# A change to a kernel

A Trainium2 kernel in raw Bass for eight cores. Each change is traced through the code before it is run; then its result is given, and at the end why.

## The reference

~~~python
import math
import jax, jax.numpy as jnp
from jax import lax
import numpy as np
D_MODEL = 1024
BATCH = 8
SEQ = 2048
DEPTH = 4
DEC_BATCH = 128
DEC_SEQ = 8
PAST_LEN = 16384
PAGE_SIZE = 128
N_MIXERS = 2
POOL_WINDOWS = (2, 4, 8, 16)
POOL_GROUPS = len(POOL_WINDOWS)
POOL_GW = D_MODEL // POOL_GROUPS
POOL_MAXW = max(POOL_WINDOWS)
POOL_BUF = POOL_MAXW - 1
GLA_HEADS = 4
GLA_DK = D_MODEL // 2
GLA_DV = D_MODEL
GLA_DKH = GLA_DK // GLA_HEADS
GLA_DVH = GLA_DV // GLA_HEADS
GLA_GATE_RANK = 16
GLA_GATE_TEMP = 16.0
GLA_CHUNK = 32
GLA_IN = 2 * GLA_DK + 2 * GLA_DV + GLA_GATE_RANK
D_FF = ((8 * D_MODEL + 3 * 256 - 1) // (3 * 256)) * 256
N_POOL_LAYERS = (DEPTH + 1) // 2
N_GLA_LAYERS = DEPTH // 2
EPS = 1e-6
kernel_name = "pool_gla_hybrid_decoder_step"
def rmsnorm(x, g):
    xf = x.astype(jnp.float32)
    y = xf * lax.rsqrt(jnp.mean(xf * xf, axis=-1, keepdims=True) + EPS)
    return y.astype(x.dtype) * g
def swiglu(h, w1, w3, w2):
    return (jax.nn.silu(h @ w1) * (h @ w3)) @ w2
def pool_mixer(u, ctx, pos, w_pool, scale):
    B, T, D = u.shape
    ext = jnp.concatenate([jnp.zeros((B, 1, D), u.dtype), ctx.astype(u.dtype), u], axis=1)
    cs = jnp.cumsum(ext.astype(jnp.float32), axis=1)
    lag = jnp.concatenate(
        [cs[:, POOL_MAXW - w:POOL_MAXW - w + T, g * POOL_GW:(g + 1) * POOL_GW]
         for g, w in enumerate(POOL_WINDOWS)], axis=-1)
    sums = (cs[:, POOL_MAXW:] - lag).reshape(B, T, POOL_GROUPS, POOL_GW)
    wins = jnp.array(POOL_WINDOWS, dtype=jnp.int32)
    counts = jnp.minimum(pos[:, None] + 1, wins[None, :]).astype(jnp.float32)
    pooled = sums / counts[None, :, :, None]
    diff = (pooled - u.astype(jnp.float32).reshape(B, T, POOL_GROUPS, POOL_GW)).astype(u.dtype)
    y = jnp.einsum('btgc,gcd->btgd', diff, w_pool).reshape(B, T, D) * scale
    new_ctx = ext[:, -POOL_BUF:]
    return y, new_ctx
def gla_recurrence(q, k, v, log_a, S0):
    B, T, H, _ = q.shape
    C = min(GLA_CHUNK, T)
    n = -(-T // C)
    pad = n * C - T
    def prep(t):
        t = jnp.pad(t.astype(jnp.float32), ((0, 0), (0, pad), (0, 0), (0, 0)))
        return t.reshape(B, n, C, H, t.shape[-1]).transpose(1, 0, 3, 2, 4)
    qs, ks, vs, gs = prep(q), prep(k), prep(v), prep(log_a)
    mask = jnp.tril(jnp.ones((C, C), dtype=bool))[:, :, None]
    def step(S, inp):
        qc, kc, vc, gc = inp
        b = jnp.cumsum(gc, axis=2)
        diff = b[:, :, :, None, :] - b[:, :, None, :, :]
        decay = jnp.exp(jnp.where(mask, diff, -jnp.inf))
        A = jnp.einsum('bhid,bhjd,bhijd->bhij', qc, kc, decay)
        o = jnp.einsum('bhij,bhjv->bhiv', A, vc) + jnp.einsum('bhid,bhdv->bhiv', qc * jnp.exp(b), S)
        b_last = b[:, :, -1:, :]
        S_new = jnp.exp(b_last[:, :, 0, :, None]) * S + jnp.einsum('bhjd,bhjv->bhdv', kc * jnp.exp(b_last - b), vc)
        return S_new, o
    S_fin, os_ = lax.scan(step, S0.astype(jnp.float32), (qs, ks, vs, gs))
    o = os_.transpose(1, 0, 3, 2, 4).reshape(B, n * C, H, -1)[:, :T]
    return o, S_fin
def gla_mixer(u, S0, w_in, w_a2, b_a, norm_w, w_o):
    B, T, _ = u.shape
    proj = u @ w_in
    q = proj[..., :GLA_DK].reshape(B, T, GLA_HEADS, GLA_DKH) * (GLA_DKH ** -0.5)
    k = proj[..., GLA_DK:2 * GLA_DK].reshape(B, T, GLA_HEADS, GLA_DKH)
    v = proj[..., 2 * GLA_DK:2 * GLA_DK + GLA_DV].reshape(B, T, GLA_HEADS, GLA_DVH)
    r = proj[..., 2 * GLA_DK + GLA_DV:2 * GLA_DK + 2 * GLA_DV]
    a_low = proj[..., 2 * GLA_DK + 2 * GLA_DV:]
    log_a = (jax.nn.log_sigmoid((a_low @ w_a2 + b_a).astype(jnp.float32)) / GLA_GATE_TEMP)
    log_a = log_a.reshape(B, T, GLA_HEADS, GLA_DKH)
    o, S = gla_recurrence(q, k, v, log_a, S0)
    o = o * lax.rsqrt(jnp.mean(o * o, axis=-1, keepdims=True) + EPS)
    o = o.astype(u.dtype) * norm_w.reshape(GLA_HEADS, GLA_DVH)
    o = o.reshape(B, T, GLA_DV) * jax.nn.silu(r)
    return o @ w_o, S.astype(S0.dtype)
def trunk(x, pool_ctx, gla_S, pos, norm_mix, norm_ffn, norm_final, pool_w, pool_scale,
          gla_w_in, gla_w_a2, gla_b_a, gla_norm, gla_w_o, ffn_w1, ffn_w3, ffn_w2):
    new_pool, new_gla = [], []
    for i in range(DEPTH):
        h = rmsnorm(x, norm_mix[i])
        j = i // N_MIXERS
        if i % N_MIXERS == 0:
            y, c = pool_mixer(h, pool_ctx[j], pos, pool_w[j], pool_scale[j])
            new_pool.append(c)
        else:
            y, S = gla_mixer(h, gla_S[j], gla_w_in[j], gla_w_a2[j], gla_b_a[j], gla_norm[j], gla_w_o[j])
            new_gla.append(S)
        x = x + y
        x = x + swiglu(rmsnorm(x, norm_ffn[i]), ffn_w1[i], ffn_w3[i], ffn_w2[i])
    return rmsnorm(x, norm_final), jnp.stack(new_pool), jnp.stack(new_gla)
def setup_inputs(seed: int = 0) -> dict:
    key = jax.random.key(seed)
    ks = jax.random.split(key, 20)
    f32 = jnp.float32
    nrm = lambda k, shape, s: jax.random.normal(k, shape, f32) * s
    return {
        "x_prompt": nrm(ks[0], (BATCH, SEQ, D_MODEL), 1.0),
        "x_sample": nrm(ks[1], (DEC_BATCH, DEC_SEQ, D_MODEL), 1.0),
        "state_pool": nrm(ks[2], (N_POOL_LAYERS, DEC_BATCH, POOL_BUF, D_MODEL), 1.0),
        "state_gla": nrm(ks[3], (N_GLA_LAYERS, DEC_BATCH, GLA_HEADS, GLA_DKH, GLA_DVH), 0.3),
        "norm_mix": 1.0 + nrm(ks[4], (DEPTH, D_MODEL), 0.02),
        "norm_ffn": 1.0 + nrm(ks[5], (DEPTH, D_MODEL), 0.02),
        "norm_final": 1.0 + nrm(ks[6], (D_MODEL,), 0.02),
        "pool_w": nrm(ks[7], (N_POOL_LAYERS, POOL_GROUPS, POOL_GW, POOL_GW), POOL_GW ** -0.5),
        "pool_scale": 1.0 + nrm(ks[8], (N_POOL_LAYERS, D_MODEL), 0.1),
        "gla_w_in": nrm(ks[9], (N_GLA_LAYERS, D_MODEL, GLA_IN), D_MODEL ** -0.5),
        "gla_w_a2": nrm(ks[10], (N_GLA_LAYERS, GLA_GATE_RANK, GLA_DK), GLA_GATE_RANK ** -0.5),
        "gla_b_a": nrm(ks[11], (N_GLA_LAYERS, GLA_DK), 0.1),
        "gla_norm": 1.0 + nrm(ks[12], (N_GLA_LAYERS, GLA_DV), 0.02),
        "gla_w_o": nrm(ks[13], (N_GLA_LAYERS, GLA_DV, D_MODEL), GLA_DV ** -0.5),
        "ffn_w1": nrm(ks[14], (DEPTH, D_MODEL, D_FF), D_MODEL ** -0.5),
        "ffn_w3": nrm(ks[15], (DEPTH, D_MODEL, D_FF), D_MODEL ** -0.5),
        "ffn_w2": nrm(ks[16], (DEPTH, D_FF, D_MODEL), D_FF ** -0.5),
    }
def reference(x_prompt, x_sample, state_pool, state_gla, norm_mix, norm_ffn, norm_final, pool_w, pool_scale,
              gla_w_in, gla_w_a2, gla_b_a, gla_norm, gla_w_o, ffn_w1, ffn_w3, ffn_w2):
    B, T = x_prompt.shape[0], x_prompt.shape[1]
    Bs, Ts = x_sample.shape[0], x_sample.shape[1]
    pos_prompt = jnp.arange(T, dtype=jnp.int32)
    pos_sample = PAST_LEN + jnp.arange(Ts, dtype=jnp.int32)
    pool0 = jnp.zeros((N_POOL_LAYERS, B, POOL_BUF, D_MODEL), x_prompt.dtype)
    gla0 = jnp.zeros((N_GLA_LAYERS, B, GLA_HEADS, GLA_DKH, GLA_DVH), jnp.float32)
    y_prompt, new_pool_prompt, new_gla_prompt = trunk(
        x_prompt, pool0, gla0, pos_prompt, norm_mix, norm_ffn, norm_final, pool_w, pool_scale,
        gla_w_in, gla_w_a2, gla_b_a, gla_norm, gla_w_o, ffn_w1, ffn_w3, ffn_w2)
    y_sample, new_pool_sample, new_gla_sample = trunk(
        x_sample, state_pool, state_gla, pos_sample, norm_mix, norm_ffn, norm_final, pool_w, pool_scale,
        gla_w_in, gla_w_a2, gla_b_a, gla_norm, gla_w_o, ffn_w1, ffn_w3, ffn_w2)
    return (y_prompt, y_sample, new_pool_prompt, new_gla_prompt, new_pool_sample, new_gla_sample)
~~~

## The kernel

This version passes the check below. Parts that the changes do not touch are left out, as marked.

~~~python
import contextlib
import collections
import numpy as np
import concourse.bass as bass
import concourse.mybir as mybir
from concourse.bass_utils import run_bass_kernel_spmd
F32 = mybir.dt.float32
BF16 = mybir.dt.bfloat16
AF = mybir.ActivationFunctionType
ALU = mybir.AluOpType
D = 1024
NC8 = 8
NCH = 8
# ... lines 14 to 16 left out
NT = SEQ + NSS * TS
# ... lines 18 to 21 left out
STS = [(0, 512), (512, 512), (1024, 512), (1536, 512), (2048, 128)]
SAMPLE = 4
# ... lines 24 to 27 left out
V_MIX = 0
# ... lines 29 to 33 left out
C_ID = 0
# ... lines 35 to 37 left out
C_IC = 400
NCONST = 460
# ... lines 40 to 42 left out
class Prog:
# ... lines 44 to 51 left out
        self.at = {e: 0.0 for e in self.ENGS}
# ... lines 53 to 57 left out
    def regions(ap):
# ... lines 59 to 77 left out
        if inner_s != 1 or nouter > 64:
            hi = f0 + sum((c - 1) * abs(s) for s, c in free) + 1
# ... lines 80 to 86 left out
        return ap.tensor.name.startswith("ps")
# ... lines 88 to 95 left out
        for lo, hi in ranges:
# ... lines 97 to 113 left out
    def add(self, eng, fn, reads=(), writes=(), is_dma=False, extra=(), took=0.3):
# ... lines 115 to 203 left out
    def finalize(self, nc, stack):
# ... lines 205 to 242 left out
        for ins in allins:
# ... lines 244 to 259 left out
            for k, (sem, val, d) in need_d.items():
# ... lines 261 to 263 left out
                ins.waits.append((sem, val))
# ... lines 265 to 268 left out
            for d in sorted(need_e.values(), key=lambda x: -x.uid):
                if known[d.eng] >= d.semval:
                    continue
                ins.waits.append((self.esem[d.eng], d.semval))
# ... lines 273 to 301 left out
class Step:
    __slots__ = ("fn", "need", "give", "urgent", "lane", "seq", "cells")
    def __init__(self, fn, need=(), give=(), urgent=False, lane=0):
        self.fn = fn
        self.urgent = urgent
        self.need = tuple(need)
        self.give = tuple(give)
        self.lane = lane
        self.seq = None
        self.cells = None
# ... lines 312 to 322 left out
class Ring:
# ... lines 324 to 334 left out
    def pump(self, most=None):
# ... lines 336 to 338 left out
        while most != 0 and self.free and self.todo:
            s = self.free.popleft()
            key, load = self.todo.popleft()
            self.held[key] = (s, load(s))
            most = most - 1 if most is not None else None
    def view(self, key):
        if self.still and key not in self.held:
            load = [f for k, f in self.todo if k == key][0]
# ... lines 347 to 351 left out
    def done(self, key):
        if self.still:
            return
        s, _ = self.held.pop(key)
# ... lines 356 to 360 left out
        for _ in range(k):
# ... lines 362 to 371 left out
def merge(P, banks, rings, counts, main, groups, slack, behind):
# ... lines 373 to 408 left out
    while True:
# ... lines 410 to 423 left out
        if heads:
# ... lines 425 to 429 left out
            if pick is None:
# ... lines 431 to 435 left out
                if cand:
                    t, _, s = min(cand)
# ... lines 438 to 446 left out
def build_program():
# ... lines 448 to 474 left out
    with stack:
        def sb(name, shape, dt):
            return stack.enter_context(nc.sbuf_tensor(name, list(shape), dt))
        xT = sb("xT", [128, NCH, NT], F32)
        hT = sb("hT", [128, NCH, NT], BF16)
# ... lines 480 to 485 left out
        cst = sb("cst", [128, NCONST], F32)
        smk = sb("smk", [128, NSCAN], BF16)
        idb = sb("idb", [128, 128], BF16)
# ... lines 489 to 498 left out
        class Area:
            def __init__(self, at):
                self.at = at
            def take(self, nbytes):
                r = self.at
                self.at += (nbytes + 127) // 128 * 128
                assert self.at <= ARENA_BYTES, self.at
                return r
            def f(self, n):
                o = self.take(4 * n)
                return arena[:, o // 4: o // 4 + n]
            def b(self, n):
                o = self.take(2 * n)
                return arena_b[:, o // 2: o // 2 + n]
# ... lines 513 to 519 left out
        def mm(out, lhsT, rhs, start=True, stop=True):
            k = many(rhs) * (4 if rhs.dtype == F32 else 1)
            return P.add("pe", lambda e: e.matmul(out, lhsT, rhs, start=start, stop=stop),
                         reads=[lhsT, rhs], writes=[out], took=max(k, 128) / 2400.0 + 0.003)
# ... lines 524 to 539 left out
        def tt(eng, out, in0, in1, op):
            return P.add(eng, lambda e: e.tensor_tensor(out, in0, in1, op), reads=[in0, in1], writes=[out],
                         took=dve_us(many(out)))
# ... lines 543 to 546 left out
        def stt(out, in0, scalar, in1, op0, op1):
            reads = [in0, in1] + ([] if isinstance(scalar, (int, float)) else [scalar])
            return P.add("dve", lambda e: e.scalar_tensor_tensor(out, in0, scalar, in1, op0, op1),
                         reads=reads, writes=[out], took=dve_us(many(out)) + 0.03)
        def scan(out, data0, data1, initial, op0, op1):
            reads = [data0, data1] + ([] if isinstance(initial, (int, float)) else [initial])
            return P.add("dve", lambda e: e.tensor_tensor_scan(out, data0, data1, initial, op0, op1),
                         reads=reads, writes=[out], took=dve_us(2 * many(out)))
        def cp(eng, out, in_):
            if eng == "act":
                return act(out, in_, AF.Copy)
            return P.add(eng, lambda e: e.tensor_copy(out, in_), reads=[in_], writes=[out], took=dve_us(many(out)))
        def memset(eng, out, val):
            return P.add(eng, lambda e: e.memset(out, val), writes=[out], took=dve_us(many(out)))
        def dma(q, out, in_):
            k = 1
            for _, c in list(out.ap):
                k *= c
            return P.add(q, lambda e: e.dma_start(out=out, in_=in_), reads=[in_], writes=[out], is_dma=True,
                         took=k * 4 / 220e3)
        def vcol(base, idx):
            return vecs[:, base + idx: base + idx + 1]
        dma("act", cst[:, 0:128], consts_d[:, 0:128])
        dma("act", vecs[:, :], vecs_d)
        dma("act", cst[:, 128:NCONST], consts_d[:, 128:NCONST])
        dma("pool", smk[:, :], scanm_d)
        ident = cst[:, C_ID:C_ID + 128]
        cp("dve", idb[:, :], ident)
# ... lines 575 to 577 left out
        ts1("dve", gnh, gnh, 0.5, ALU.mult)
        for j in range(2):
            ps2 = vecs[:, V_PSC + j * 8:V_PSC + j * 8 + 2]
            ts1("dve", ps2, ps2, 0.5, ALU.mult)
        fring = Ring(P, [s[:, :] for s in fslots])
        gring = Ring(P, [s[:, :] for s in gslots])
        def blocks_of(p):
            sizes = (6, 6, 6, 4) if p == 8 else (6, 8, 8)
            return [(sum(sizes[:i]), g) for i, g in enumerate(sizes)]
        def plan_ffn(p, l):
# ... lines 588 to 591 left out
            def rows(c0, g, m):
                def load(s):
                    v = s[:, 0:g * 256].rearrange("p (k n) -> p k n", k=g)
                    dma("pool", v, w2[l][c0 * 128:(c0 + g) * 128, m * 128:(m + 2) * 128]
                        .rearrange("(k p) n -> p k n", p=128))
                    return v
                return load
            def wide(c0, i):
                def load(s):
                    v = s.rearrange("p (k n) -> p k n", k=2)
                    dma("pool", v, w2[l][(c0 + 2 * i) * 128:(c0 + 2 * i + 2) * 128, :]
                        .rearrange("(k p) n -> p k n", p=128))
                    return v
                return load
            for bi, (c0, g) in enumerate(blocks_of(p)):
                for pr in range(g // 2):
                    fring.plan((p, bi, "w1", pr), cols(w1, c0 + 2 * pr))
                    fring.plan((p, bi, "w3", pr), cols(w3, c0 + 2 * pr))
                if p == 8 and bi == 3:
                    for i in range(g // 2):
                        fring.plan((p, bi, "w2", i), wide(c0, i))
                    continue
                for mp in range(4):
                    fring.plan((p, bi, "w2", mp), rows(c0, g, 2 * mp))
        def plan_gla(p, j):
            wi = w_in[j].rearrange("(k p) n -> p k n", p=128)
            def qk(h):
                def load(s):
                    v = s.rearrange("p (a k n) -> p a k n", a=2, k=8)
                    for a in range(2):
                        dma("pool", v[:, a], wi[:, :, a * 512 + h * 128:a * 512 + (h + 1) * 128])
                    return v
                return load
            def vr(h, base):
                def load(s):
                    v = s.rearrange("p (k n) -> p k n", k=8)
                    dma("pool", v, wi[:, :, base + h * 256:base + (h + 1) * 256])
                    return v
                return load
            def wo(h):
                def load(s):
                    v = s.rearrange("p (k n) -> p k n", k=2)
                    dma("pool", v, w_o[j][h * 256:(h + 1) * 256, :].rearrange("(k p) n -> p k n", p=128))
                    return v
                return load
            for h in range(4):
                gring.plan((p, h, "qk"), qk(h))
                gring.plan((p, h, "v"), vr(h, 1024))
                gring.plan((p, h, "r"), vr(h, 2048))
                gring.plan((p, h, "o"), wo(h))
        def plan_pool(j):
            def load(s):
                v = s.rearrange("p (g k n) -> p g k n", g=4, k=2)
                dma("pool", v, pool_w[j].rearrange("g (k p) n -> p g k n", p=128))
                return v
            gring.plan(("pw", j), load)
        rsn = Count()
        counts = [rsn]
        def norm_stat_steps(t, got, need=(), lane=0, pair=True):
            t0, n = STS[t]
            def sq(c):
                act(hT[:, c:c + 2, t0:t0 + n], xT[:, c:c + 2, t0:t0 + n], AF.Square, scale=1.0 / 32.0)
            def ones(cs):
                for c in cs:
                    mm(got["b"][:, 0:n], onesb[:, :], hT[:, c, t0:t0 + n], start=(c == 0),
                       stop=(c == (3 if pair else NCH - 1)))
# ... lines 658 to 664 stand in the diff
            def s3():
                if pair:
                    got["b"] = banks.get()
                ones(range(0, 4) if pair else range(4, 8))
                rs = rstd[rsn.next() % 2 if lane == 0 else lane % 2]
                act(rs[:, 0:n], got["b"][:, 0:n], AF.Ln, bias=EPS)
                act(rs[:, 0:n], rs[:, 0:n], AF.Exp, scale=-0.5)
                banks.put(got["b"])
                got["rs"] = rs
            return [Step(lambda c=c: sq(c), [("xm",) + k[1:] + (c + 1,) for k in need], lane=lane) for c in (0, 2, 4, 6)] + [
                Step(s2, lane=lane), Step(s3, lane=lane)]
        def weave(body, tail):
            at = len(body) - 4
            out = body[:at + 2]
            for i in range(2):
                out += [tail[i], body[at + 2 + i]]
            return out + tail[2:]
        def norm_steps(t, gbase, need=(), give=(), lane=0, pair=True):
            t0, n = STS[t]
            got = {"rs": rstd[0]}
            def apply(cs):
                for c in cs:
                    stt(hT[:, c, t0:t0 + n], xT[:, c, t0:t0 + n], vcol(gbase, c), got["rs"][:, 0:n],
                        ALU.mult, ALU.mult)
            return norm_stat_steps(t, got, need, lane, pair) + [
                Step(lambda: apply(range(0, 4)), urgent=True, lane=lane),
                Step(lambda: apply(range(4, 8)), give=give, urgent=True, lane=lane)]
        def ffn_steps(p, l, half, tanh):
            tiles = HALVES[half]
            steps = []
            nth = Count()
            counts.append(nth)
            def ab(bi, c0, pr, jj, t, last):
                t0, n = STS[t]
                j = 2 * pr + jj
                cs = slice(jj * 128, (jj + 1) * 128)
                st = {}
                def s1():
                    W1 = fring.view((p, bi, "w1", pr))
                    a = st["a"] = banks.get()
                    for k in range(NCH):
                        mm(a[:, 0:n], W1[:, k, cs], hT[:, k, t0:t0 + n], start=(k == 0), stop=(k == NCH - 1))
                    th = st["th"] = fth[nth.next() % 2]
                    if tanh:
                        act(th[:, 0:n], a[:, 0:n], AF.Tanh, scale=0.5)
                    else:
                        act(th[:, 0:n], a[:, 0:n], AF.Silu)
                        banks.put(a)
                    if last:
                        fring.done((p, bi, "w1", pr))
                def s2():
                    W3 = fring.view((p, bi, "w3", pr))
                    b = banks.get()
                    th = st["th"]
                    if tanh:
                        stt(th[:, 0:n], th[:, 0:n], 1.0, st["a"][:, 0:n], ALU.add, ALU.mult)
                        banks.put(st["a"])
                    for k in range(NCH):
                        mm(b[:, 0:n], W3[:, k, cs], hT[:, k, t0:t0 + n], start=(k == 0), stop=(k == NCH - 1))
                    tt("dve", gb[:, j, HCOL[t]:HCOL[t] + n], th[:, 0:n], b[:, 0:n], ALU.mult)
                    banks.put(b)
                    if last:
                        fring.done((p, bi, "w3", pr))
                need = [("fn", l, t)] if bi == 0 and j == 0 else []
                return [Step(s1, need), Step(s2)]
            def yy(bi, g, m, t, last, give):
                t0, n = STS[t]
                wide = p == 8 and bi == 3
                def s():
                    py = banks.get()
                    ms = slice((m % 2) * 128, (m % 2 + 1) * 128)
                    for j in range(g):
# ... lines 737 to 740 left out
                        mm(py[:, 0:n], wt, gb[:, j, HCOL[t]:HCOL[t] + n], start=(j == 0), stop=(j == g - 1))
                    x = xT[:, m, t0:t0 + n]
                    if tanh:
                        stt(x, py[:, 0:n], 0.5, x, ALU.mult, ALU.add)
                    else:
                        tt("dve", x, py[:, 0:n], x, ALU.add)
                    banks.put(py)
                    if last and wide:
                        if m == NCH - 1:
# ... lines 750 to 753 left out
                return Step(s, give=give)
            blocks = blocks_of(p)
            for bi, (c0, g) in enumerate(blocks):
                final = bi == len(blocks) - 1
                abs_ = {(pr, t): [x for jj in range(2) for x in ab(bi, c0, pr, jj, t, t == tiles[-1] and jj == 1)]
                        for pr in range(g // 2) for t in tiles}
                ys = {(m, t): yy(bi, g, m, t, t == tiles[-1] and (m % 2 == 1),
                                 ([("xm", l, t, m)] + [("x", l, t)] * (m == NCH - 1)) if final else ())
                      for m in range(NCH) for t in tiles}
                if p == 8 and final:
                    for t in tiles:
                        for pr in range(g // 2):
                            steps += abs_[pr, t]
                        steps += [ys[m, t] for m in range(NCH)]
                    continue
                if p == 1 and bi == 0:
                    for t in (0, 1):
                        for pr in range(g // 2):
                            steps += abs_[pr, t]
                        steps += [ys[m, t] for m in range(NCH)]
                    for pr in range(g // 2):
                        steps += abs_[pr, SAMPLE]
                    steps += [ys[m, SAMPLE] for m in range(NCH)]
                    continue
                if bi == 0:
                    order = [(pr, t) for t in tiles for pr in range(g // 2)]
                else:
                    order = [(pr, t) for pr in range(g // 2) for t in tiles]
                for o_ in order:
                    steps += abs_[o_]
                if final:
                    steps += [ys[m, t] for t in tiles for m in range(NCH)]
                else:
# ... lines 787 to 846 stand in the diff
            def grp(g):
                def s():
                    PW = gring.view(("pw", j))
                    for m in range(2):
                        pb = banks.get()
                        for k in range(2):
                            mm(pb[:, 0:n], PW[:, g, k, m * 128:(m + 1) * 128], hT[:, 2 * g + k, t0:t0 + n],
                               start=(k == 0), stop=(k == 1))
                        c = 2 * g + m
                        stt(xT[:, c, t0:t0 + n], pb[:, 0:n], vcol(V_PSC + j * 8, c), xT[:, c, t0:t0 + n],
                            ALU.mult, ALU.add)
                        banks.put(pb)
                return s
            return [Step(grp(g)) for g in range(4)]
        ebn = Count()
        counts.append(ebn)
        def pool_prompt_steps(l, si, need=(), pair=True):
            j = l // 2
            t0, n = STS[si]
            got = {}
            def chunk(c):
                def s():
# ... lines 869 to 899 stand in the diff
            si = SAMPLE
            t0, n = STS[si]
            got = {}
            ES = ESF[:, 16:384].rearrange("p (b n) -> p b n", b=16)
            SW3 = SWN[:, :].rearrange("p (b n) -> p b n", b=16)
            def s0():
                for part, (r0, nr) in enumerate([(0, 128), (128, 112)]):
                    dma("sp", STG[part][0:nr, :], sp_in[j].rearrange("b r d -> (b r) d")[r0:r0 + nr, :])
                dma("sp", nps[j][:, 0:7, :], sp_in[j][:, 8:15, :])
                memset("dve", ESF[:, 0:16], 0.0)
            def ctx(c):
                def s():
                    pc = banks.get()
                    for part, (r0, nr) in enumerate([(0, 128), (128, 112)]):
                        mm(pc[:, r0:r0 + nr], STG[part][0:nr, c * 128:(c + 1) * 128], ident[0:nr, 0:nr])
                    cp("act", ES[:, :, 0:15], pc[:, 0:240].rearrange("p (b r) -> p b r", b=16))
                    banks.put(pc)
                return s
            def chunk(c):
# ... lines 919 to 926 stand in the diff
                        return
                    scan(SWN[:, :], ESF[:, 16:384], ESF[:, 16 - w:384 - w], 0.0, ALU.add, ALU.subtract)
                    stt(hT[:, c, t0:t0 + n].rearrange("p (b t) -> p b t", b=16), SW3[:, :, 15:23], 1.0 / w,
                        ES[:, :, 15:23], ALU.mult, ALU.subtract)
                return s
            def turn(c):
                def s():
                    if c % 4 == 0:
                        got["u"] = banks.get()
                    mm(got["u"][:, (c % 4) * 128:(c % 4 + 1) * 128], USc[:, :], ident)
                    if c % 4 == 3:
                        got["u%d" % (c // 4)] = got["u"]
                return s
            def outs():
                for half in range(2):
                    cp("act", STG[0][:, half * 512:(half + 1) * 512], got["u%d" % half][:, :])
                    banks.put(got["u%d" % half])
                for b in range(NSS):
                    dma("sp", nps[j][b, 7:15, :], STG[0][b * 8:(b + 1) * 8, :])
            steps = [Step(s0, urgent=True)] + norm_stat_steps(si, got, need, pair=pair)
            for c in range(NCH):
                steps += [Step(ctx(c)), Step(chunk(c), urgent=True), Step(turn(c))]
            return steps + pool_mm_steps(j, si) + [Step(outs)]
        def pool_out(j):
            def outp():
# ... lines 952 to 958 stand in the diff
                gring.done(("pw", j))
            return Step(outp)
        def pool_steps(l, half):
            steps = []
            for t in HALVES[half]:
                need = [("x", l - 1, t)] if l > 0 else []
                pair = l + half > 0
                ns = norm_steps(t, V_FFN + l * 8, give=[("fn", l, t)], pair=pair)
                if t == SAMPLE:
                    steps += pool_sample_steps(l, need, pair) + ns
                else:
                    steps += weave(pool_prompt_steps(l, t, need, pair), ns)
            if half == 1:
                steps.append(pool_out(l // 2))
            return steps
        GA = Area(0)
        Ust = GA.f(1024).rearrange("p (h n) -> p h n", h=4)
        ec = GA.f(64).rearrange("p (h t n) -> p h t n", h=4, t=4)
        ecs = GA.f(16)
        e1 = GA.f(512)
        Ep = GA.f(512)
        qtb = [GA.b(512) for _ in range(2)]
        kt = GA.b(512)
# ... lines 982 to 987 left out
        tmpf_o = [GA.take(2048) for _ in range(2)]
        tmpf = [arena[:, o // 4:o // 4 + 512] for o in tmpf_o]
        Sbf = GA.b(1280).rearrange("p (t n) -> p t n", t=5)
        S0f = [GA.f(512).rearrange("p (b n) -> p b n", b=2) for _ in range(3)]
        S0b = [GA.b(512).rearrange("p (b n) -> p b n", b=2) for _ in range(4)]
# ... lines 993 to 995 left out
        def gla_steps(p, l, half):
            j = l // 2
            tiles = HALVES[half]
# ... lines 999 to 1004 left out
            if half == 0:
                steps.append(Step(gate_w, urgent=True, lane=2))
            def alow(t):
                t0, n = STS[t]
                def s():
                    pb = banks.get()
                    for k in range(NCH):
                        mm(pb[0:16, 0:n], WAL[:, k, :], hT[:, k, t0:t0 + n], start=(k == 0), stop=(k == NCH - 1))
                    cp("act", AL[0:16, HCOL[t]:HCOL[t] + n], pb[0:16, 0:n])
                    banks.put(pb)
                return Step(s, lane=2)
            for t in tiles:
                steps += norm_steps(t, V_MIX + l * 8, need=[("x", l - 1, t)], lane=2) + [alow(t)]
            units = [(h, t) for h in range(4) for t in tiles]
            def unit(i):
                h, t = units[i]
                t0, n = STS[t]
                nt = n // 128
                smp = t == SAMPLE
                tg0 = t0 // 128
                first, lastu = t in (0, 2), t == tiles[-1]
                qt = qtb[i % 2]
                mask = cst[:, C_MASK_S:C_MASK_S + 128] if smp else cst[:, C_MASK_P:C_MASK_P + 128]
# ... lines 1028 to 1034 left out
                def g1a():
                    X = B["X"] = banks.get()
                    mm(X[:, 0:n], WA[0:17, h * 128:(h + 1) * 128], AL[0:17, HCOL[t]:HCOL[t] + n])
# ... lines 1038 to 1041 left out
                def g2():
                    scan(e1[:, 0:n], sm, e1[:, 0:n], 0.0, ALU.mult, ALU.add)
                    act(Ep[:, 0:n], e1[:, 0:n], AF.Exp, scale=-1.0 / 16.0)
                    act(e1[:, 0:n], e1[:, 0:n], AF.Exp, scale=1.0 / 16.0)
                    if smp:
                        cp("dve", ecs[:, :], Ep[:, 7:128:8])
                    else:
                        cp("dve", ec[:, h, t, :], Ep[:, 127:512:128])
                def q():
                    b = banks.get()
                    for k in range(NCH):
                        mm(b[:, 0:n], W("qk")[:, 0, k, :], hT[:, k, t0:t0 + n], start=(k == 0), stop=(k == NCH - 1))
                    stt(qt[:, 0:n], b[:, 0:n], scale_q, Ep[:, 0:n], ALU.mult, ALU.mult)
                    banks.put(b)
                def k_():
                    b = banks.get()
                    for k in range(NCH):
                        mm(b[:, 0:n], W("qk")[:, 1, k, :], hT[:, k, t0:t0 + n], start=(k == 0), stop=(k == NCH - 1))
                    tt("dve", kt[:, 0:n], b[:, 0:n], e1[:, 0:n], ALU.mult)
                    banks.put(b)
                    drop("qk")
                def r(c):
                    def s():
                        b = banks.get()
                        for k in range(NCH):
                            mm(b[:, 0:n], W("r")[:, k, c * 128:(c + 1) * 128], hT[:, k, t0:t0 + n],
# ... lines 1068 to 1166 left out
                    def f():
                        for e in es:
                            for i_ in range(2):
                                b_ = 2 * e + i_
                                for c in range(2):
                                    mm(B["O"][c][:, b_ * 8:b_ * 8 + 8], S0b[e % 4][:, i_, c * 128:(c + 1) * 128],
                                       qt[:, b_ * 8:b_ * 8 + 8], start=False, stop=(b_ == NSS - 1))
                            if e < 4:
                                s0b_load(e + 4)
                        if es[-1] == 7:
                            osq()
                    return f
                def eighth(e):
                    def f():
                        Sf = S0f[e % 3]
                        q_ = e // 2
                        Db = banks.get()
                        mm(Db[:, :], khs[32 * q_:32 * q_ + 32, :], vm[32 * q_:32 * q_ + 32, (e % 2) * 2:(e % 2) * 2 + 2, :])
                        tt("dve", Sf, Sf, Db[:, :].rearrange("p (b n) -> p b n", b=2), ALU.add)
                        banks.put(Db)
                        for i_ in range(2):
                            b_ = 2 * e + i_
                            act(Sf[:, i_, :], Sf[:, i_, :], AF.Copy, scale=ecs[:, b_:b_ + 1])
                        dma("sp", ngs[j][2 * e:2 * e + 2, h].rearrange("b d v -> d b v"), Sf)
                        if e + 3 < 8:
                            s0f_load(e + 3)
# ... lines 1193 to 1234 left out
            for i in range(len(U) + 1):
# ... lines 1236 to 1256 left out
                st(Bu.get("g"), urgent=True, lane=BA)
# ... lines 1258 to 1266 left out
                if Bu and Bu["h"] == 3:
                    ns = norm_steps(Bu["t"], V_FFN + l * 8, give=[("fn", l, Bu["t"])], lane=BA)
                    steps.append(ns[0])
# ... lines 1270 to 1274 left out
                st(N.get("g2"), urgent=True, lane=PR)
# ... lines 1276 to 1279 left out
        FA = Area(0)
        ystg = [FA.f(1024) for _ in range(6)]
        dg = FA.f(1024).rearrange("p (c n) -> p c n", c=8)
        rst = [FA.f(32) for _ in range(2)]
        def final_steps(half):
            steps = []
            def gains():
                for c in range(NCH):
                    ts1("dve", dg[:, c, :], ident, vcol(V_FIN, c), ALU.mult)
            if half == 0:
                steps.append(Step(gains))
            def tile(t):
                t0, n = STS[t]
                nt = n // 128
                rs = rst[t % 2]
                got = {}
                def sq(c):
                    act(hT[:, c:c + 2, t0:t0 + n], xT[:, c:c + 2, t0:t0 + n], AF.Square, scale=1.0 / 32.0)
                def stat():
                    b = banks.get()
                    for x in range(nt):
                        for c in range(NCH):
                            mm(b[:, x * 8:x * 8 + 8], hT[:, c, t0 + x * 128:t0 + (x + 1) * 128], onesb[:, 0:8],
                               start=(c == 0), stop=(c == NCH - 1))
                    act(rs[:, 0:nt * 8], b[:, 0:nt * 8], AF.Ln, bias=EPS)
                    act(rs[:, 0:nt * 8], rs[:, 0:nt * 8], AF.Exp, scale=-0.5)
                    banks.put(b)
                def turn(i):
                    x, hf = i // 2, i % 2
                    def s():
                        pb = got[i] = banks.get()
                        for cc in range(4):
                            c = hf * 4 + cc
                            mm(pb[:, cc * 128:(cc + 1) * 128], xT[:, c, t0 + x * 128:t0 + (x + 1) * 128], dg[:, c, :])
                    return s
                def out(i):
                    x, hf = i // 2, i % 2
                    tg = t0 // 128 + x
                    def s():
                        st = ystg[tg % 6]
                        o_ = st[:, hf * 512:(hf + 1) * 512]
                        if hf == 0:
                            act(o_, got[i][:, :], AF.Copy, scale=rs[:, x * 8:x * 8 + 1])
                        else:
                            ts1("dve", o_, got[i][:, :], rs[:, x * 8:x * 8 + 1], ALU.mult)
                            dma("sp", y_out[tg * 128:(tg + 1) * 128, :], st)
                        banks.put(got[i])
                    return s
                early = 6 if t == 3 else 0
                for c in (0, 2, 4, 6):
                    steps.append(Step(lambda c=c: sq(c), [("xm", 3, t, c + 1)]))
                steps.extend(Step(turn(i)) for i in range(early))
                steps.append(Step(stat))
                for i in range(2 * nt):
                    if i >= early:
                        steps.append(Step(turn(i)))
                    steps.append(Step(out(i)))
                    if i == early - 1:
                        steps.extend(Step(turn(k)) for k in range(early, 2 * nt))
                        early = 2 * nt
            for t in HALVES[half]:
                tile(t)
            return steps
        plan_pool(0)
        plan_gla(2, 0)
        plan_gla(3, 0)
        plan_pool(1)
        plan_gla(6, 1)
        plan_gla(7, 1)
        for p in range(1, 9):
            plan_ffn(p, (p - 1) // 2)
        gring.pump(1)
        gring.lend(fring, 4)
        def pump_all():
            if not fring.still:
                fring.pump()
                gring.pump()
        main = [[] for _ in range(10)]
        side = [[] for _ in range(10)]
        for p in range(1, 9):
            main[p] = ffn_steps(p, (p - 1) // 2, (p - 1) % 2, p in (2, 3, 6, 7))
        for p in range(0, 8):
            l, half = p // 2, p % 2
# ... lines 1363 to 1369 stand in the diff
                for c in range(NCH):
                    side[p] += p0[6 + c:7 + c] + more[c * per:(c + 1) * per]
                side[p] += [Step(pump_all, urgent=True)] + p0[14:] + p1[6:]
                side[p] += input_steps(SAMPLE) + p2[:1] + p2[1:]
                continue
            side[p] += pool_steps(l, half) if l % 2 == 0 else gla_steps(p, l, half)
        side[8] = final_steps(0)
        side[9] = final_steps(1)
        flat = [x for m in main for x in m]
        groups = [side[0] + side[1], side[2] + side[3], side[4] + side[5], side[6] + side[7], side[8] + side[9]]
        merge(P, banks, [fring, gring], counts, flat, groups, 0.15, BEHIND)
        P.finalize(nc, stack)
        with nc.Block() as block:
            @block.tensor
            def _(e):
                P.emit("pe", e)
            @block.scalar
            def _(e):
                P.emit("act", e)
            @block.vector
            def _(e):
                P.emit("dve", e)
            @block.gpsimd
            def _(e):
                P.emit("pool", e)
            @block.sync
            def _(e):
                P.emit("sp", e, final=True)
    return nc, P
def _make_consts():
# ... lines 1400 to 1408 left out
    for g in range(4):
        w = 2 << g
        t = np.arange(15)
        c[:, C_IC + g * 15:C_IC + (g + 1) * 15] = (1.0 / np.minimum(t + 1, w)).astype(np.float32)[None, :]
# ... lines 1413 to 1418 left out
def _colvec(v):
    v = np.asarray(v, np.float32).reshape(-1, NCH, 128)
    return np.ascontiguousarray(v.transpose(2, 0, 1).reshape(128, -1))
_CACHE = {}
def kernel(x_prompt, x_sample, state_pool, state_gla, norm_mix, norm_ffn, norm_final, pool_w, pool_scale,
# ... lines 1424 to 1428 left out
    nc, _ = _CACHE["nc"]
# ... lines 1430 to 1438 left out
    for c in range(NC8):
# ... lines 1440 to 1444 left out
        in_maps.append(m)
# ... lines 1446 to 1455 left out
~~~

## The check

Each version is built for the chip and then run in the instruction-level simulator with its race detector on. The run must end, and the outputs must be finite and agree with the reference within bounds. A version can fail by a data race, a semaphore race, a deadlock, NaN or inf, wrong values, a read of memory that it has not written, or a refusal by the build. The simulator fills memory that was never written with NaN and refuses most reads of bytes that still belong to an earlier tile.

## Change 1, to the kernel above

~~~diff
--- before.py
+++ after.py
@@ -658,7 +658,7 @@
             def s2():
                 if pair:
                     lo, hi = hT[:, 0:4, t0:t0 + n], hT[:, 4:8, t0:t0 + n]
-                    tt("pool", lo, lo, hi, ALU.add)
+                    tt("dve", lo, lo, hi, ALU.add)
                     return
                 got["b"] = banks.get()
                 ones(range(0, 4))
@@ -787,60 +787,38 @@
                     steps += [ys[m, t] for m in range(NCH) for t in tiles]
             return steps
         PA = Area(0)
-        EB = [PA.f(528) for _ in range(4)]
-        WB = [PA.f(512) for _ in range(2)]
-        HAL = PA.f(128).rearrange("p (c n) -> p c n", c=8)
-        WL = PA.f(8)
+        EC = PA.f(8 * 544).rearrange("p (c n) -> p c n", c=8)
+        WB = [PA.f(528) for _ in range(2)]
         T15 = PA.f(15)
         STG = [PA.f(1024) for _ in range(2)]
         ESF = PA.f(384)
         SWN = PA.f(368)
         USc = PA.f(128)
-        IA = Area(PA.at)
-        iobuf = STG
-        ihi = [IA.b(1024) for _ in range(2)]
-        ilo = [IA.b(1024) for _ in range(2)]
         IF = Area(PA.at)
-        iobuf4 = STG + [IF.f(1024) for _ in range(2)]
+        iobuf = STG + [IF.f(1024)]
         def input_steps(si):
             t0, n = STS[si]
             steps = []
-            plain = True
             def one(t):
-                io, hi, lo = iobuf[t % 2], ihi[t % 2], ilo[t % 2]
-                if plain:
-                    io = iobuf4[t % 4]
-                def s1():
+                io = iobuf[t % 3]
+                def load():
                     dma("sp", io, xin[t * 128:(t + 1) * 128, :])
-                def conv():
-                    cp("act", hi[:, :], io[:, :])
-                    tt("dve", lo[:, :], io[:, :], hi[:, :], ALU.subtract)
-                def s2():
+                def turn():
                     for half in range(2):
                         pb = banks.get()
                         for cc in range(4):
                             c = half * 4 + cc
-                            if plain:
-                                mm(pb[:, cc * 128:(cc + 1) * 128], io[:, c * 128:(c + 1) * 128], ident)
-                                continue
-                            mm(pb[:, cc * 128:(cc + 1) * 128], hi[:, c * 128:(c + 1) * 128], idb[:, :],
-                               start=True, stop=False)
-                            mm(pb[:, cc * 128:(cc + 1) * 128], lo[:, c * 128:(c + 1) * 128], idb[:, :],
-                               start=False, stop=True)
-                        cp("act" if half == 0 or plain else "dve", xT[:, half * 4:half * 4 + 4, t * 128:(t + 1) * 128],
+                            mm(pb[:, cc * 128:(cc + 1) * 128], io[:, c * 128:(c + 1) * 128], ident)
+                        cp("act", xT[:, half * 4:half * 4 + 4, t * 128:(t + 1) * 128],
                            pb[:, :].rearrange("p (c n) -> p c n", c=4))
                         banks.put(pb)
-                return s1, s2, conv
+                return Step(load, urgent=True), Step(turn)
             pairs = [one(t) for t in range(t0 // 128, (t0 + n) // 128)]
-            ahead = 3 if plain else 2
-            for pr in pairs[:ahead]:
-                steps.append(Step(pr[0], urgent=True))
-            for i, (_, s2, conv) in enumerate(pairs):
-                if not plain:
-                    steps.append(Step(conv))
-                if i + ahead < len(pairs):
-                    steps.append(Step(pairs[i + ahead][0], urgent=True))
-                steps.append(Step(s2))
+            steps += [p[0] for p in pairs[:2]]
+            for i, (_, turn) in enumerate(pairs):
+                if i + 2 < len(pairs):
+                    steps.append(pairs[i + 2][0])
+                steps.append(turn)
             return steps
         def pool_mm_steps(j, t):
             t0, n = STS[t]
@@ -869,31 +847,28 @@
                     w = 2 << (c // 2)
                     rs = got["rs"]
                     en = ebn.next()
-                    Eb = EB[en % 4]
+                    Eb = EC[:, c, :]
                     Wb = WB[en % 2]
-                    if si == 0:
-                        memset("pool", Eb[:, 0:16], 0.0)
-                    else:
-                        cp("pool", Eb[:, 0:16], HAL[:, c, :])
-                    stt(Eb[:, 16:16 + n], xT[:, c, t0:t0 + n], vcol(V_MIX + l * 8, c), rs[:, 0:n],
+                    lo = 33 - w
+                    stt(Eb[:, 32:32 + n], xT[:, c, t0:t0 + n], vcol(V_MIX + l * 8, c), rs[:, 0:n],
                         ALU.mult, ALU.mult)
-                    cp("pool", HAL[:, c, :], Eb[:, n:n + 16])
                     if w == 2:
                         if si == 0:
-                            cp("dve", Eb[:, 15:16], Eb[:, 16:17])
-                        tt("dve", hT[:, c, t0:t0 + n], Eb[:, 15:15 + n], Eb[:, 16:16 + n], ALU.subtract)
-                        return
-                    scan(Wb[:, 0:n], Eb[:, 16:16 + n], Eb[:, 16 - w:16 - w + n],
-                         0.0 if si == 0 else WL[:, c:c + 1], ALU.add, ALU.subtract)
+                            cp("dve", Eb[:, 31:32], Eb[:, 32:33])
+                        tt("dve", hT[:, c, t0:t0 + n], Eb[:, 31:31 + n], Eb[:, 32:32 + n], ALU.subtract)
+                    else:
+                        scan(Wb[:, 0:n + w - 1], Eb[:, lo:32 + n], Eb[:, lo - w:32 + n - w], 0.0, ALU.add, ALU.subtract)
+                        stt(hT[:, c, t0:t0 + n], Wb[:, w - 1:w - 1 + n], 1.0 / w, Eb[:, 32:32 + n], ALU.mult, ALU.subtract)
+                    if si == 0 and w > 2:
+                        g = c // 2
+                        tt("dve", T15[:, :], Wb[:, w - 1:w + 14], cst[:, C_IC + g * 15:C_IC + (g + 1) * 15], ALU.mult)
+                        tt("dve", hT[:, c, 0:15], T15[:, :], Eb[:, 32:47], ALU.subtract)
                     if si < 3:
-                        cp("pool", WL[:, c:c + 1], Wb[:, n - 1:n])
-                    stt(hT[:, c, t0:t0 + n], Wb[:, 0:n], 1.0 / w, Eb[:, 16:16 + n], ALU.mult, ALU.subtract)
-                    if si == 0:
-                        g = c // 2
-                        tt("dve", T15[:, :], Wb[:, 0:15], cst[:, C_IC + g * 15:C_IC + (g + 1) * 15], ALU.mult)
-                        tt("dve", hT[:, c, 0:15], T15[:, :], Eb[:, 16:31], ALU.subtract)
+                        cp("pool", Eb[:, 32 - w:32], Eb[:, n + 32 - w:n + 32])
                 return s
-            return (norm_stat_steps(si, got, need, pair=pair) + [Step(chunk(c), urgent=True) for c in range(NCH)]
+            def clean():
+                memset("dve", EC[:, :, 0:32], 0.0)
+            return ([Step(clean)] * (si == 0) + norm_stat_steps(si, got, need, pair=pair) + [Step(chunk(c), urgent=True) for c in range(NCH)]
                     + pool_mm_steps(j, si))
         def pool_sample_steps(l, need=(), pair=True):
             j = l // 2
@@ -919,8 +894,9 @@
                 def s():
                     w = 2 << (c // 2)
                     rs = got["rs"]
-                    stt(USc[:, :], xT[:, c, t0:t0 + n], vcol(V_MIX + l * 8, c), rs[:, 0:n], ALU.mult, ALU.mult)
-                    cp("pool", ES[:, :, 15:23], USc[:, :].rearrange("p (b t) -> p b t", b=16))
+                    stt(ES[:, :, 15:23], xT[:, c, t0:t0 + n].rearrange("p (b t) -> p b t", b=16), vcol(V_MIX + l * 8, c),
+                        rs[:, 0:n].rearrange("p (b t) -> p b t", b=16), ALU.mult, ALU.mult)
+                    cp("act", USc[:, :].rearrange("p (b t) -> p b t", b=16), ES[:, :, 15:23])
                     if w == 2:
                         tt("dve", hT[:, c, t0:t0 + n].rearrange("p (b t) -> p b t", b=16), ES[:, :, 14:22],
                            ES[:, :, 15:23], ALU.subtract)
@@ -952,7 +928,7 @@
                 for half in range(2):
                     pb = banks.get()
                     for cc in range(4):
-                        mm(pb[0:15, cc * 128:(cc + 1) * 128], HAL[:, half * 4 + cc, 1:16], ident)
+                        mm(pb[0:15, cc * 128:(cc + 1) * 128], EC[:, half * 4 + cc, 529:544], ident)
                     cp("act", STG[1][0:15, half * 512:(half + 1) * 512], pb[0:15, :])
                     banks.put(pb)
                 dma("sp", npp[j], STG[1][0:15, :])
@@ -1363,7 +1339,8 @@
             if p == 0:
                 ps = pool_steps(0, 0)
                 each = 6 + NCH + 4 + 8
-                p0, p1, p2 = ps[:each], ps[each:2 * each], ps[2 * each:]
+                p0, p1, p2 = ps[1:each + 1], ps[each + 1:2 * each + 1], ps[2 * each + 1:]
+                side[p].append(ps[0])
                 side[p] += input_steps(0) + p0[:6] + input_steps(1) + p1[:6]
                 more = [s for si in (2, 3) for s in input_steps(si)]
                 per = (len(more) + 7) // 8
~~~

### Trace

1. Hunks in order.
 - `s2`: the pair add over `hT` moves from pool to dve.
 - Area `PA`: `EB`, `HAL` and `WL` go. `EC` [128, 8, 544] fp32 arrives, `WB` grows to 528 columns, and `ihi`/`ilo` and one input buffer go.
 - `input_steps`: three buffers instead of four, two loads ahead, only the plain path.
 - `pool_prompt_steps.chunk`: data now sits at column 32 of `EC[:, c, :]`. The scan starts at `lo = 33 - w` with initial 0.0, and the halo is copied inside `EC`. A `clean` memset step is added for `si == 0`.
 - `pool_sample_steps.chunk`: the stt writes `ES` directly, and `USc` is copied from it on act.
 - `pool_out`: reads `EC[..., 529:544]`.
 - Phase 0 slicing: `ps[0]` is peeled off.

2. Is the moved add legal? `lo` and `hi` are both bf16 SBUF operands starting at partition 0, so no quadrants differ. `tt` declares its reads and writes, and the four later `ones` matmuls read columns that the add declares as written. Closed.

3. Space. Before, the four `EB` take 2176 each after padding (8704), `WB` 4096, `HAL` 512 and `WL` 128, or 13440. After, `EC` is 8 * 544 * 4 = 17408 and two `WB` of 2112 pad to 2176 each, or 21760. `T15` 128, `STG` 8192, `ESF` 1536, `SWN` 1536 and `USc` 512 add 11904, so `PA.at` = 33664. One extra input buffer brings it to 37760, against 33536 at the old peak. `ARENA_BYTES` and part of `GA` are left out, so no total against the limit can be formed. The growth is 4224 bytes.

4. Input ring. With `t % 3` and two loads ahead, pair 0 issues the load of t=2 before turn 0, and pair 1 issues the load of t=3 into buffer 0 after turn 0 was recorded. The next tile's first load, t=4, uses buffer 1, whose reader, turn 1, is recorded earlier. Each dma declares its destination as written, and the matmuls declare their reads. Does the sample tile t=16 (16 % 3 = 1) use `STG[1]` against `pool_sample_steps`? Both go through `P.add` with those regions. Closed on the printed declarations; the body of `add` is left out.

5. Phase 0 slicing. A prompt tile has 6 norm-stat steps, 8 chunks, 4 matmul groups and 8 tail steps, so `each` = 26. With `clean`, tile 0's list has 27. `weave` computes `at = len(body) - 4`, so the leading entry stays at index 0. `ps[0]` is `clean`, `p0 = ps[1:27]`, `p1 = ps[27:53]`, and the rest is the sample. The slices are right. Layer 2 keeps `clean` at the head of its list.

6. Are all bytes of `EC` written before they are read? `clean` zeroes columns 0..31 of all eight chunks. The stt writes 32..543. For w=16 the scan reads from `lo - w` = 1 and from `lo` = 17. `pool_out` reads 529..543, written by tile 3's stt. Output length is n + w - 1 = 527, inside 528. Both scan inputs have length 527: 544 - 17 and 528 - 1. No unwritten read and no bound passed.

7. Sample chunk. `ES[:, :, 15:23]` is [128, 16, 8], which matches the rearranged `xT` and `rs`. Columns 0..14 come from `ctx`, and `ESF[:, 0:16]` is zeroed. `USc` on act reads what the stt wrote, with both declared. Values are the same as before.

8. Scan arithmetic, tile 0, w=4. The operator order is state = (state + data0) - data1, as the gate scan's mult/add use shows. `lo` = 29; data0 starts at column 29 and data1 at column 25. Output i is the sum of E[29..29+i] minus the sum of E[25..25+i]. At i = 3 it is E[29..32] minus E[25..28]. The latter are zero from `clean`, so the window sum at column 32 is right. The later terms cancel properly. The head correction reads `Wb[:, w-1:w+14]`, which is the first 15 tokens. Tile 0 is right.

9. Halo after tile 0: `cp("pool", Eb[:, 32 - w:32], Eb[:, n + 32 - w:n + 32])`. For w=4 this fills columns 28..31 with E[540..543], four values. A window of 4 ending at column 32 needs columns 29..32, only three halo values.

10. Does the extra value at column 28 matter in tile 1? The general output at i >= w-1 is the wanted window minus the sum of E[lo-w..lo-1], here E[25..28]. Columns 25..27 are still zero, but column 28 is now token 508's value. data0 begins at column 29, so this value is never added, while data1 subtracts it at i = 3. The state at column 32 is E[29]+E[30]+E[31]+E[32] - E[28].

11. Does a later step cancel it? From i = 4 on, data1 removes E[29], E[30] and so on, all of which were added. Nothing restores E[28], so all 512 tokens of the tile carry the offset -E[28]. For w=16 the same happens: `lo` = 17, data1 at i = 15 is column 16, and the copy filled 16..31, so the offset is -E[16]. For w=8 it is -E[24].

12. Is any zeroing done between tiles? `clean` is only in the list for `si == 0`, and no other printed line writes column 32 - w. Tiles 1, 2 and 3 each see the previous tile's value there. The w == 2 branch avoids the scan and reads only column 31, so chunks 0 and 1 are right.

13. Size. The `hT` value is Wb/w - E. E is an rms-normalised entry near 1 in magnitude. The error is about 1/4 for w=4, 1/8 for w=8 and 1/16 for w=16, constant over each channel's 512 tokens. It passes through `pool_w` and `V_PSC` into `xT` for prompt tokens 512..2047, and again in layer 2. bf16 rounding of those values is around 0.4 percent, far smaller. `y_prompt` and the later states inherit it.

14. Ordering around the halo copy: for w=16, the widest, the pool copy reads 528..543 and writes 16..31 of the same chunk. The scan before it reads 16..31, and the next tile's stt overwrites 528..543. All are declared through `P.add`, and source and destination are disjoint. The outcome in step 10 does not depend on schedule.

15. Weighing. The remaining risks are the arena total with unseen sizes and unseen tracker lines, neither shown to fail. The off-by-one between the w-wide halo copy and `lo = 33 - w` is certain on every schedule and finite. The forecast is that the run ends with finite prompt outputs that differ from the reference from token 512 onward.

Verdict before the run: it gives wrong values (chance of passing: 4 in 100).

### Result

The version gave wrong values.

~~~text
output 0 (8, 2048, 1024): relative error 1.706e-01 (under 2e-2 is asked for); farthest at (5, 932, 414): -2.445251941680908 for -1.1578943729400635
output 1 (128, 8, 1024): relative error 6.370e-03 (under 2e-2 is asked for); farthest at (124, 1, 551): -0.1042994037270546 for -0.05470259487628937
output 2 (2, 8, 15, 1024): relative error 1.037e-01 (under 2e-2 is asked for); farthest at (1, 2, 2, 371): -0.646716296672821 for 0.10358843952417374
output 3 (2, 8, 4, 128, 256): relative error 1.971e-01 (under 2e-2 is asked for); farthest at (1, 6, 3, 50, 173): -14.456375122070312 for -9.179523468017578
output 4 (2, 128, 15, 1024): relative error 2.315e-03 (under 2e-2 is asked for); farthest at (1, 68, 7, 354): -1.114060640335083 for -1.074811339378357
output 5 (2, 128, 4, 128, 256): relative error 6.754e-03 (under 2e-2 is asked for); farthest at (1, 51, 1, 106, 212): 19.991378784179688 for 19.826547622680664
~~~

## Trying a fix

Steps 9 to 12 found it: the `w`-wide halo copy fills column `32 - w`, which the scan subtracts without having added. Output 0 fails at token 932, past 512. Outputs 2 and 3 inherit the error at index 1, the second pool and GLA layers; sample outputs 1, 4 and 5 pass.

~~~diff
--- before.py
+++ after.py
@@ -865,5 +865,5 @@
                         tt("dve", hT[:, c, 0:15], T15[:, :], Eb[:, 32:47], ALU.subtract)
                     if si < 3:
-                        cp("pool", Eb[:, 32 - w:32], Eb[:, n + 32 - w:n + 32])
+                        cp("pool", Eb[:, 33 - w:32], Eb[:, n + 33 - w:n + 32])
                 return s
             def clean():
~~~

The copy now fills exactly `w - 1` columns from `lo = 33 - w`. Columns `lo - w` to `lo - 1` keep the zeros of `clean`, so each full window equals its wanted sum. For `w == 2`, column 31 is still copied. No space or step is added, and source and destination stay disjoint. The remaining risk is a second prompt fault hidden by the first, such as the early `clean` in layer 2; the passing sample outputs make it unlikely. Chance of passing: 93 in 100.

The patched version passed the check.

The pass confirms that the halo width was the fault: the patch cures it, adds no order and gives up no part of the change. The sample outputs are weak evidence on a second prompt fault, since their path does not read `EC`; the pass itself answers that doubt. No run tested the other hunks alone. The printed code shows no second fault. The patched version was not run on a chip.

## Why change 1 failed

The deciding rule comes from the code: a windowed scan that starts from 0.0 is right only if every column that `data1` subtracts was added earlier or is zero. Before the change, `WL` carried the running sum into the next tile. That sum already held the columns that `data1` then removed, so the full 16-column copy in `HAL` was harmless. The fault is in the arithmetic that the program asks for, so a chip would be harmed too (not run).

The trace in hindsight. Steps 9 and 10 decided it, and steps 11 and 12 showed that nothing cancels or clears the stray value; all four hold. Recounted: `each` 26, scan length 527, `PA.at` 33664 and growth 4224 bytes all hold. The sample results fit step 7. Steps 3, 4 and 14 rested on the left-out `ARENA_BYTES` and body of `add`. The space doubt is settled, because the version was built and run. The patched version keeps the same buffers and has its reads and writes declared in the same way, so those doubts did not fail its check. The trace named no second fault, and the patched version's pass showed none.

To carry over. When a carried scan state is replaced by a warm-up over a halo, run the second tile by hand and check that every column the subtracting operand reads was either added earlier or is still zero.
